# A change to a kernel

A Trainium2 kernel in Tile for eight cores. Each change is traced through the code before it is run; then its result is given, and at the end why.

## The inputs

From the reference program:

~~~python
D_MODEL = 2048
BATCH = 1
SEQ = 512
DEPTH = 1
GRID_W = 64
HEAD_DIM = 128
MIX_WIDTH = D_MODEL
NA_WIDTH = MIX_WIDTH // 2
DA_WIDTH = MIX_WIDTH - NA_WIDTH
NA_HEADS = NA_WIDTH // HEAD_DIM
DA_HEADS = DA_WIDTH // HEAD_DIM
DA_QK_DIM = HEAD_DIM // 2
NA_WIN_ROWS_MAX = 8
NA_WIN_COLS = 16
T5_BUCKETS = 32
T5_MAX_DIST = 128
D_FF = -(-8 * D_MODEL // (3 * 256)) * 256
Q_BLOCK = 128
EPS = 1e-6
PROJ_WIDTH = 3 * NA_WIDTH + 2 * DA_HEADS * 2 * DA_QK_DIM + DA_WIDTH
kernel_name = "hybrid_na_diffattn_adaln_block"
_drawn_inputs = setup_float32
def setup_float32(seed: int = 0) -> dict:
    key = jax.random.key(0)
    ks = jax.random.split(key, 20)
    f32 = jnp.float32
    D = D_MODEL
    nrm = lambda k, shape, s: jax.random.normal(k, shape, f32) * s
    return {
        "x": nrm(ks[0], (BATCH, SEQ, D), 1.0),
        "c": nrm(ks[1], (BATCH, D), 1.0),
        "w_ada": nrm(ks[2], (DEPTH, D, 6 * D), 0.5 * D ** -0.5),
        "b_ada": nrm(ks[3], (DEPTH, 6 * D), 0.01),
        "norm1_g": 1.0 + nrm(ks[4], (DEPTH, D), 0.02),
        "w_in": nrm(ks[5], (DEPTH, D, PROJ_WIDTH), D ** -0.5),
        "na_rpb": nrm(ks[6], (DEPTH, NA_HEADS, 2 * NA_WIN_ROWS_MAX - 1, 2 * NA_WIN_COLS - 1), 0.5),
        "na_out_g": 1.0 + nrm(ks[7], (DEPTH, NA_WIDTH), 0.02),
        "da_lambda": nrm(ks[8], (DEPTH, 4, DA_QK_DIM), 0.1),
        "da_subln_g": 1.0 + nrm(ks[9], (DEPTH, HEAD_DIM), 0.02),
        "t5_table": nrm(ks[10], (T5_BUCKETS, DA_HEADS), 0.5),
        "w_out": nrm(ks[11], (DEPTH, MIX_WIDTH, D), MIX_WIDTH ** -0.5),
        "norm2_g": 1.0 + nrm(ks[12], (DEPTH, D), 0.02),
        "w_gate": nrm(ks[13], (DEPTH, D, D_FF), D ** -0.5),
        "w_up": nrm(ks[14], (DEPTH, D, D_FF), D ** -0.5),
        "w_down": nrm(ks[15], (DEPTH, D_FF, D), D_FF ** -0.5),
        "final_g": 1.0 + nrm(ks[16], (D,), 0.02),
    }
def setup_float32(seed=0):
    import zlib
    import numpy as np
    out = dict(_drawn_inputs(seed))
    spreads = {}
    factors = {'b_ada': 3.978,
     'norm1_g': 8.0,
     'na_out_g': 8.0,
     'da_lambda': 5.745,
     'da_subln_g': 8.0,
     't5_table': 2.825,
     'norm2_g': 8.0,
     'final_g': 2.906}
    for name, (base, spread) in spreads.items():
        noise = np.random.default_rng([zlib.crc32(name.encode()), seed]).standard_normal(out[name].shape)
        drawn = base * np.exp(spread * noise) if base else spread * noise
        out[name] = __import__('jax').numpy.asarray(drawn.astype(out[name].dtype))
    for name, factor in factors.items():
        out[name] = (out[name] * factor).astype(out[name].dtype)
    return out
def setup_inputs():
    return {k: jnp.asarray(v).astype(jnp.bfloat16) for k, v in setup_float32(0).items()}
~~~

## The kernel

This version passes the check below. Parts that the changes do not touch are left out, as marked.

~~~python
import concourse.bass as bass
from concourse import mybir
BF = mybir.dt.bfloat16
HF = mybir.dt.float16
F32 = mybir.dt.float32
AF = mybir.ActivationFunctionType
OP = mybir.AluOpType
AX = mybir.AxisListType
EPS = 1e-6
NEG = -1.0e30
ALL = ("core_a", "core_b", "hbm")
T5_STARTS = [(-511, 15), (-90, 14), (-63, 13), (-45, 12), (-31, 11), (-22, 10), (-15, 9), (-11, 8),
             (-7, 7), (-6, 6), (-5, 5), (-4, 4), (-3, 3), (-2, 2), (-1, 1), (0, 0), (1, 17), (2, 18),
             (3, 19), (4, 20), (5, 21), (6, 22), (7, 23), (8, 24), (12, 25), (16, 26), (23, 27),
             (32, 28), (46, 29), (64, 30), (91, 31), (512, -1)]
def input_shard_spec():
    return {
        "na_rpb": (None, ALL, None, None),
        "na_out_g": (None, ALL),
        "t5_table": (None, ALL),
        "w_out": (None, None, ALL),
        "norm2_g": (None, ALL),
        "w_gate": (None, None, ALL),
        "w_up": (None, None, ALL),
        "w_down": (None, None, ALL),
        "final_g": (ALL,),
    }
def kernel(tc, ins, outs):
    nc = tc.nc
    V, S, G, T, Y = nc.vector, nc.scalar, nc.gpsimd, nc.tensor, nc.sync
    cores = [list(range(8))]
    pid = Y.partition_id()
    out = outs[0][0]
    def dep(a, b, sync=True):
        if not sync:
            return
        tc.add_manual_dep(a.ins, b.ins.name, mybir.DependencyInfo(
            mybir.DependencyClass.Sync if sync else mybir.DependencyClass.NoSync,
            mybir.DependencyReason.DATA), reason="order")
    queue = []
    def load(dst, src, depth=4, after=None):
        i = Y.dma_start(out=dst, in_=src)
        if len(queue) >= depth:
            dep(i, queue[-depth])
        if after is not None:
            dep(i, after)
        queue.append(i)
        return i
    PEo = tc.manual_schedule()
    with (tc.sbuf_pool(name="sb", bufs=1) as sb,
          tc.psum_pool(name="ps", bufs=1) as ps,
          tc.tile_pool(name="dr", bufs=1, space=bass.MemoryType.DRAM) as dr,
          PEo):
        NB = {"pj": 3, "sc": 2, "tr": 2, "mi": 1}
        def bank(shape, dt, name, tag="mi"):
            return ps.tile(shape, dt, name=name, tag=tag, bufs=NB[tag])
        MA = sb.tile([128, 8, 2], F32, name="MA")
        MB = sb.tile([128, 8, 2], F32, name="MB")
        M2 = sb.tile([128, 8, 4], F32, name="M2")
        ODA = sb.tile([128, 8, 512], BF, name="ODA", tag="r6", bufs=2)
        ONA = sb.tile([128, 8, 512], BF, name="ONA", tag="r6", bufs=2)
        SNA = sb.tile([128, 512], BF, name="SNA")
        X2R = sb.tile([128, 2, 8, 2, 256], BF, name="X2R", tag="r7", bufs=1)
        S2R = sb.tile([128, 2, 256], BF, name="S2R")
        arena = sb.tile([128, 12736], BF, name="arena", tag="r5", bufs=1)
        apos = [0]
        def at(n, dt=HF):
            o = apos[0]
            apos[0] += n
            assert apos[0] <= 12736
            return arena[:, o:o + n].bitcast(dt)
        with tc.collective(replica_groups=cores, sems=14, stream="one",
                           shared_outs=[MA[:], MB[:], M2[:], ODA[:], ONA[:], SNA[:], X2R[:], S2R[:]]) as c1:
            S.preload_act_table_set("natural_log_exp_and_others")
            epsc = sb.tile([128, 1], F32, name="epsc")
            V.memset(epsc[:], EPS)
            def rsqrt(dst, src, scale=1.0, bias=None, tmp=None):
                tmp = dst if tmp is None else tmp
                S.activation(tmp, src, AF.Ln, scale=scale, bias=epsc[:] if bias is None else bias)
                S.activation(dst, tmp, AF.Exp, scale=-0.5)
            def gather(cc, k, dst, src, pat="R p f -> S p R f"):
                inc = cc.remote_dma_broadcast_einops(dst, src, remote_sem=cc.sems[k], repeat=pat)
                cc.wait_inc(cc.sems[k], inc, acquire=[dst])
            cg = sb.tile([32, 128], BF, name="cg")
            S.dma_start(out=cg[0:16, :], in_=ins["c"][0].rearrange("(k p) -> k p", p=128))
            S.dma_start(out=cg[16:32, :], in_=ins["norm1_g"][0].rearrange("(k p) -> k p", p=128))
            trow = sb.tile([1, 32], BF, name="trow")
            S.dma_start(out=trow[:], in_=ins["t5_table"][:, :].rearrange("a b -> b a"))
            grow = sb.tile([4, 128], BF, name="grow")
            rp = sb.tile([15, 31], BF, name="rp")
            S.dma_start(out=rp[:], in_=ins["na_rpb"][0, 0])
            wav = ins["w_ada"][0].rearrange("(k p) f -> p k f", p=128)
            poff = pid * 256 + (pid // 4) * 1024
            brow = sb.tile([2, 256], BF, name="brow")
            brow2 = sb.tile([4, 256], BF, name="brow2")
            ad1 = [sb.tile([128, 16, 256], BF, name=f"ad1{s}", tag="r4", bufs=2) for s in range(2)]
            winv = ins["w_in"][0].rearrange("(k p) f -> p k f", p=128)
            SEG = [3072, 4096, 5120, 0, 1024, 2048]
            wi = sb.tile([128, 16, 6, 128], BF, name="wi", tag="r1", bufs=1)
            def load_wi(k0, k1, segs, after=None):
                for s in segs:
                    load(wi[:, k0:k1, s, :], winv[:, k0:k1, bass.ds(pid * 128 + SEG[s], 128)],
                         after=after if s == segs[0] else None)
            def load_ad1(s, h, after=None):
                load(ad1[s][:, 8 * h:8 * h + 8], wav[:, 8 * h:8 * h + 8, bass.ds(poff + 1024 * s, 256)], after=after)
            mps = {}
            xa = sb.tile([128, 4, 2048], BF, name="xa", tag="r2", bufs=2)
            xn = sb.tile([128, 4, 2048], HF, name="xn", tag="r2", bufs=2)
            xv = ins["x"][0].rearrange("(t p) f -> p t f", p=128)
            for t in range(3):
                load(xa[:, t], xv[:, t])
            for s in range(2):
                Y.dma_start(out=brow[s:s + 1, :], in_=ins["b_ada"][:, bass.ds(poff + 1024 * s, 256)])
            load(xa[:, 3], xv[:, 3])
            load_ad1(0, 0)
            load_ad1(0, 1)
            load_wi(0, 4, range(3))
            load_wi(4, 6, range(3))
            lamt = sb.tile([128, 4, 64], BF, name="lamt")
            Y.dma_start(out=lamt[:].rearrange("p a b -> p (a b)"),
                        in_=ins["da_lambda"][:, :, :].rearrange("o a b -> o (a b)").to_broadcast([128, 256]))
            Y.dma_start(out=grow[0:2], in_=ins["norm2_g"][0].rearrange("(k p) -> k p", p=128))
            Y.dma_start(out=grow[2:3], in_=ins["na_out_g"][:, :])
            Y.dma_start(out=grow[3:4], in_=ins["da_subln_g"][:, :])
            Y.dma_start(out=brow2[:], in_=ins["b_ada"][0].rearrange("(s q) -> s q", s=6)[2:6, bass.ds(pid * 256, 256)])
            onesb = sb.tile([128, 128], BF, name="onesb")
            V.memset(onesb[:], 1.0)
            ident = sb.tile([128, 128], BF, name="ident")
            G.affine_select(out=ident[:], in_=onesb[:], pattern=[[-1, 128]], compare_op=OP.is_equal, fill=0.0,
                            base=0, channel_multiplier=1)
            id16 = sb.tile([128, 128], HF, name="id16")
# ... lines 132 to 134 left out
            flip = sb.tile([128, 128], BF, name="flip")
            G.affine_select(out=flip[:], in_=onesb[:], pattern=[[1, 128]], compare_op=OP.is_equal, fill=0.0,
                            base=-127, channel_multiplier=1)
            onef = sb.tile([128, 1], F32, name="onef")
            V.memset(onef[:], 1.0)
            rows_ = {}
            def rowsum(k, dst, sq_, n, nm, perm=None):
                pr = bank([128, n], F32, "pr" + nm, "tr")
                for j in range(len(sq_)):
                    T.matmul(pr[:], lhsT=onesb[:], rhs=sq_[j], start=(j == 0), stop=(j == len(sq_) - 1))
                row = sb.tile([1, n], BF, name="row" + nm, tag="row", bufs=1)
                if perm is None:
                    rows_[nm] = V.tensor_copy(out=row[:], in_=pr[0:1])
                else:
                    o_, i_ = row[:].rearrange("p (r h c) -> p r h c", r=8, h=8), pr[0:1].rearrange("p (h r c) -> p r h c", r=8, h=8)
                    V.tensor_copy(out=o_[:, 0:4], in_=i_[:, 0:4])
                    S.copy(out=o_[:, 4:8], in_=i_[:, 4:8])
                gather(c1, k, dst, row[:], "R p f -> S (R p) f")
            def spread(nm, rows, n):
                pb_ = bank([128, n], F32, "pb" + nm, "tr")
                T.matmul(pb_[:], lhsT=onesb[:], rhs=rows, start=True, stop=True)
                return pb_
            def gemv(dst, w, c0, k0=0, k1=16):
                for k in range(k0, k1):
                    T.matmul(dst, lhsT=w[:, k, c0:c0 + 128], rhs=cs[:, k:k + 1], start=(k == 0), stop=(k == 15))
            Fd = dr.tile([1, 1024], BF, name="Fd")
            Pd = dr.tile([15, 48], BF, name="Pd")
            EB = dr.tile([16, 15, 32], BF, name="EB")
            EA = dr.tile([2, 8, 15, 16], BF, name="EA")
            W5 = at(896, BF)
            tB = at(256, BF).rearrange("p (a b) -> p a b", a=8)
            tA = at(128, BF).rearrange("p (a b) -> p a b", a=8)
            BX = at(384, BF)
            BB, BA = BX[:, 0:256], BX[:, 256:384]
            pda, rda, eb, ea, fda = Pd[:], ins["na_rpb"][0, 0], EB[:], EA[:], Fd[:]
            def tables(n):
                if n == 0:
                    G.dma_start(out=Fd[:], in_=Fr[:])
                    G.dma_start(out=Pd[:], in_=PB[:])
                    for h in range(2):
                        G.dma_start(out=EA[h], in_=bass.AP(rda.tensor, rda.offset + 8 - 8 * h, [[1, 8], [31, 15], [1, 16]]))
                elif n == 1:
                    G.dma_start(out=W5, in_=bass.AP(fda.tensor, fda.offset, [[1, 128], [1, 896]]))
                    G.dma_start(out=EB[:], in_=bass.AP(pda.tensor, pda.offset, [[1, 16], [48, 15], [1, 32]]))
                    for h in range(2):
                        G.dma_start(out=tA[64 * h:64 * h + 64].rearrange("p a b -> p (a b)"),
                                    in_=bass.AP(ea.tensor, ea.offset + (1 - h) * 8 * 240, [[16, 8], [240, 8], [1, 128]]))
                else:
                    for h in range(2):
                        G.dma_start(out=tB[64 * h:64 * h + 64].rearrange("p a b -> p (a b)"),
                                    in_=bass.AP(eb.tensor, eb.offset + h * 8 * 480, [[32, 8], [480, 8], [1, 256]]))
            a1 = sb.tile([128, 16], F32, name="a1")
            def mod1(s):
                M = (MA, MB)[s]
                pm = bank([128, 2], F32, f"pm{s}")
                for h in range(2):
                    gemv(pm[:, h:h + 1], ad1[s], 128 * h)
                mp = sb.tile([128, 2], F32, name=f"mp{s}")
                mps[s] = V.tensor_tensor(out=mp[:], in0=pm[:], in1=bc1[:, :, s], op=OP.add)
                gather(c1, s, M[:], mp[:])
            def modulate(s):
                M = (MA, MB)[s]
                if s == 1:
                    mod_gain(s)
                for k in range(8):
                    kt = 8 * s + k
                    sh = M[:, k // 2, (k % 2):(k % 2) + 1]
                    if k % 4 == 3:
                        S.activation(xT[:, kt], xT[:, kt], AF.Identity, scale=a1[:, kt:kt + 1], bias=sh)
                    else:
                        V.tensor_scalar(out=xT[:, kt], in0=xT[:, kt], scalar1=a1[:, kt:kt + 1], scalar2=sh,
                                        op0=OP.mult, op1=OP.add)
            def mod_gain(s):
                M = (MA, MB)[s]
                V.scalar_tensor_tensor(out=a1[:, 8 * s:8 * s + 8], in0=M[:, 4:8, :].rearrange("p a b -> p (a b)"), scalar=1.0,
                                       in1=gn1[:, 8 * s:8 * s + 8], op0=OP.add, op1=OP.mult)
            xT = sb.tile([128, 16, 512], HF, name="xT", tag="r3", bufs=1)
            ms = sb.tile([128, 4, 2], F32, name="ms")
            rx = sb.tile([128, 4], F32, name="rx")
            CA = 1152
            def x_stat(t):
                S.activation(xn[:, t, 0:CA], xa[:, t, 0:CA], AF.Square, scale=2048.0 ** -0.5, accum_out=ms[:, t, 0:1])
                V.tensor_tensor_reduce(out=xn[:, t, CA:2048], in0=xa[:, t, CA:2048], in1=xa[:, t, CA:2048],
                                       scale=1.0 / 2048, scalar=EPS, op0=OP.mult, op1=OP.add, accum_out=ms[:, t, 1:2])
            def x_rs(t):
                rsqrt(rx[:, t:t + 1], ms[:, t, 0:1], bias=ms[:, t, 1:2])
            def x_tr(t):
                x_sc(t)
                x_tp(t)
            def x_sc(t):
                V.tensor_scalar(out=xn[:, t], in0=xa[:, t], scalar1=rx[:, t:t + 1], scalar2=None, op0=OP.mult)
            def x_tp(t, hs=(0, 1)):
                for h in hs:
                    pt = bank([128, 8, 128], HF, f"pt{t}{h}", (("tr", "sc"), ("tr", "sc"), ("pj", "pj"), ("pj", "sc"))[t][h])
                    for k in range(8):
                        T.transpose(pt[:, k], xn[:, t, (8 * h + k) * 128:(8 * h + k + 1) * 128], id16[:])
                    xp.append(pt)
            def x_ev(t):
                V.tensor_copy(out=xT[:, 0:8, 128 * t:128 * t + 128], in_=xp[2 * t][:])
                S.copy(out=xT[:, 8:16, 128 * t:128 * t + 128], in_=xp[2 * t + 1][:])
            xp = []
            def warm(n, nm):
                pw = bank([128, 512], F32, "pw" + nm)
                for _ in range(n):
                    T.matmul(pw[:], lhsT=ident[:], rhs=xa[:, 0, 0:512], start=True, stop=True)
# ... lines 240 to 246 left out
            ec = sb.tile([128, 16], F32, name="ec")
            S.activation(ec[:], pc[:, 0:16], AF.Exp, scale=-1.0)
            V.tensor_scalar(out=ec[:], in0=ec[:], scalar1=1.0, scalar2=None, op0=OP.add)
            V.reciprocal(out=ec[:], in_=ec[:])
            cs = sb.tile([128, 16], HF, name="cs")
            V.tensor_tensor(out=cs[:], in0=pc[:, 0:16], in1=ec[:], op=OP.mult)
            gn1 = sb.tile([128, 16], F32, name="gn1")
            V.tensor_copy(out=gn1[:], in_=pc[:, 16:32])
            Fr = sb.tile([1, 1024], BF, name="Fr", tag="row", bufs=1)
            for (s0, b), (s1, _) in zip(T5_STARTS[:-1], T5_STARTS[1:]):
                G.tensor_copy(out=Fr[:, s0 + 511:s1 + 511], in_=trow[:, b:b + 1].to_broadcast([1, s1 - s0]))
            G.memset(Fr[:, 1023:1024], 0.0)
            x_rs(1)
# ... lines 260 to 263 left out
            x_rs(2)
            pb1 = bank([128, 2, 2], F32, "pb1", "pj")
            for h in range(2):
                T.matmul(pb1[:, h], lhsT=brow[:, 128 * h:128 * h + 128], rhs=ident[0:2, 0:2], start=True, stop=True)
            x_sc(2)
            warm(1, "2")
            x_tp(2, (0,))
            bc1 = sb.tile([128, 2, 2], F32, name="bc1")
# ... lines 272 to 279 left out
            load_ad1(1, 1)
            load_wi(6, 8, range(3))
            load_wi(8, 12, range(3))
            load_wi(12, 16, range(3))
            for hh in range(2):
                load_wi(8 * hh, 8 * hh + 4, range(3, 6))
                load_wi(8 * hh + 4, 8 * hh + 8, range(3, 6))
            xo = sb.tile([128, 4, 256], BF, name="xo", tag="xo")
            load(xo[:], xv[:, :, bass.ds(pid * 256, 256)])
            ad2 = [sb.tile([128, 16, 512], BF, name="ad2a", tag="ffa"), sb.tile([128, 16, 256], BF, name="ad2b", tag="ffb")]
            def load_ad2(t, j, s):
                for h in range(2):
                    load(t[:, 8 * h:8 * h + 8, 256 * j:256 * j + 256], wav[:, 8 * h:8 * h + 8, bass.ds(pid * 256 + 2048 * s, 256)])
            load_ad2(ad2[0], 0, 2)
            load_ad2(ad2[0], 1, 4)
            load_ad2(ad2[1], 0, 3)
            x_tp(3)
            warm(2, "3")
            x_ev(2)
            PB = sb.tile([15, 48], BF, name="PB")
            V.memset(PB[:], NEG)
            V.tensor_copy(out=PB[:, 15:31], in_=rp[:, 7:23])
            tables(0)
            x_ev(3)
            mod_gain(0)
            hT = xT
            pqd, pkd = bank([128, 512], F32, "pqd", "pj"), bank([128, 512], F32, "pkd", "pj")
            pvd = bank([128, 4, 128], F32, "pvd", "pj")
            def dk(k0, k1):
                for k in range(k0, k1):
                    T.matmul(pqd[:], lhsT=wi[:, k, 0], rhs=hT[:, k], start=(k == 0), stop=(k == 15))
                    T.matmul(pkd[:], lhsT=wi[:, k, 1], rhs=hT[:, k], start=(k == 0), stop=(k == 15))
                    for t in range(4):
                        T.matmul(pvd[:, t], lhsT=hT[:, k, 128 * t:128 * t + 128], rhs=wi[:, k, 2], start=(k == 0 and t == 0),
                                 stop=(k == 15), skip_group_check=True)
            modulate(0)
            dk(0, 4)
# ... lines 317 to 321 left out
            wo = sb.tile([128, 16, 256], BF, name="wo", tag="r4", bufs=2)
            wov = ins["w_out"][0].rearrange("(k p) f -> p k f", p=128)
            for h in (1, 0):
                load(wo[:, 8 * h:8 * h + 8], wov[:, 8 * h:8 * h + 8])
            gu = [sb.tile([128, 5, 1408], BF, name=f"gu{q}", tag="r2", bufs=2) for q in range(2)]
            gu.append(sb.tile([128, 6, 1408], BF, name="gu2", tag="r1", bufs=1))
            wgv = ins["w_gate"][0].rearrange("(k p) f -> p k f", p=128)
            wuv = ins["w_up"][0].rearrange("(k p) f -> p k f", p=128)
            def load_gu(q, k0, n, depth):
                k = 5 * q + k0
                load(gu[q][:, k0:k0 + n, 0:704], wgv[:, k:k + n], depth, rows_.get("x0", rows_.get("xo0")))
                load(gu[q][:, k0:k0 + n, 704:1408], wuv[:, k:k + n], depth)
# ... lines 334 to 337 left out
            lm = sb.tile([128, 2, 64], F32, name="lm", tag="f1", bufs=3)
            lr = sb.tile([128, 2], F32, name="lr")
            V.tensor_tensor(out=lm[:], in0=lamt[:, 0:4:2], in1=lamt[:, 1:4:2], op=OP.mult)
            V.tensor_reduce(out=lr[:], in_=lm[:], axis=AX.X, op=OP.add)
            le = sb.tile([128, 2], F32, name="le")
            S.activation(le[:], lr[:], AF.Exp)
            nlam = sb.tile([128, 1], F32, name="nlam")
# ... lines 345 to 348 left out
            def unflip(t, c0, c1, e):
                pf = bank([128, c1 - c0], F32, f"pf{c0}", "tr")
                T.matmul(pf[:], lhsT=flip[:], rhs=t[:, c0:c1], start=True, stop=True)
                if e is V:
                    V.tensor_copy(out=t[:, c0:c1], in_=pf[:])
                else:
                    S.copy(out=t[:, c0:c1], in_=pf[:])
# ... lines 356 to 369 left out
            gcol = sb.tile([128, 4], F32, name="gcol")
            bc2 = sb.tile([128, 2, 4], F32, name="bc2")
            g08 = sb.tile([128, 1], F32, name="g08")
            def gcols():
                V.tensor_copy(out=gcol[:], in_=pg[:, 0:4])
                V.tensor_copy(out=bc2[:], in_=pg[:, 4:12].rearrange("p (h s) -> p h s", h=2))
                V.tensor_scalar(out=g08[:], in0=gcol[:, 3:4], scalar1=0.8, scalar2=None, op0=OP.mult)
# ... lines 377 to 379 left out
            od = sb.tile([128, 512], BF, name="od")
            nmx = sb.tile([128, 4, 2], F32, name="nmx")
            sm = sb.tile([128, 4, 2], F32, name="sm")
            def bias_max(s_, b, m):
                V.tensor_tensor_reduce(out=s_, in0=s_, in1=b, scale=-1.0, scalar=3.0e38, op0=OP.add, op1=OP.min, accum_out=m)
            def da_scores(qt):
                for m in range(2):
                    s_ = bank([128, 512], F32, f"sd{qt}{m}", "sc")
                    T.matmul(s_[:], lhsT=qd[:, m, 128 * qt:128 * qt + 128], rhs=kd, start=True, stop=True)
                    bias_max(s_[:], W5[:, 384 - 128 * qt:896 - 128 * qt], nmx[:, qt, m:m + 1])
                    S.activation(pbuf[m][qt % 2], s_[:], AF.Exp, scale=-1.0, bias=nmx[:, qt, m:m + 1], accum_out=sm[:, qt, m:m + 1])
            def da_diag(qt):
                d = dg[qt % 2]
                V.reciprocal(out=sm[:, qt], in_=sm[:, qt])
                V.tensor_scalar(out=d[:, 0], in0=id16[:], scalar1=sm[:, qt, 0:1], scalar2=None, op0=OP.mult)
                V.tensor_scalar(out=d[:, 1], in0=id16[:], scalar1=nlam[:], scalar2=sm[:, qt, 1:2], op0=OP.mult, op1=OP.mult)
            def da_mix(qt):
                d = dg[qt % 2]
                pt = bank([128, 4, 128], F32, f"ptd{qt}", "tr")
                first = None
                for k in range(4):
                    for m in range(2):
                        a = T.matmul(pt[:, k], lhsT=pbuf[m][qt % 2][:, 128 * k:128 * k + 128], rhs=d[:, m],
                                     start=(k == 0 and m == 0), stop=(m == 1), skip_group_check=True)
                        if first is None:
                            first = a
                        elif m == 0:
                            dep(a, first, False)
                S.copy(out=aT[:, :, 128 * qt:128 * qt + 128], in_=pt[:])
            obuf = [at(128) for _ in range(2)]
            ssd = sb.tile([128, 4], F32, name="ssd")
# ... lines 411 to 413 left out
            def da_out(qt):
                po = mi[:, 128 * (qt % 3):128 * (qt % 3) + 128]
                for k in range(4):
                    T.matmul(po, lhsT=aT[:, k, 128 * qt:128 * qt + 128], rhs=vd[:, k], start=(k == 0), stop=(k == 3),
                             skip_group_check=True)
                pos[qt] = po
            def da_sq(qt):
                S.activation(obuf[qt % 2], pos[qt], AF.Square, scale=128.0 ** -0.5, accum_out=ssd[:, qt:qt + 1])
                rsqrt(ssd[:, qt:qt + 1], ssd[:, qt:qt + 1])
            def da_fin(qt):
                ob = obuf[qt % 2]
                V.tensor_scalar(out=ob, in0=pos[qt], scalar1=ssd[:, qt:qt + 1], scalar2=None, op0=OP.mult)
            def da_tr(qt):
                ob = obuf[qt % 2]
                pt = bank([128, 128], HF, f"pto{qt}", "tr")
                T.transpose(pt[:], ob, id16[:])
                ots[qt] = pt
            def da_ev(qt):
                pt = ots[qt]
                V.tensor_scalar(out=od[:, 128 * qt:128 * qt + 128], in0=pt[:], scalar1=g08[:, 0:1], scalar2=None, op0=OP.mult)
            g1c = sb.tile([128, 2], F32, name="g1c")
            m2p = sb.tile([128, 4], F32, name="m2p")
            xTo = sb.tile([128, 2, 512], BF, name="xTo")
            mq = [(n, z) for n in (4, 5, 0, 1, 2, 3) for z in range(2)]
            def mod2(cnt):
                for _ in range(cnt):
                    n, z = mq.pop(0)
                    i, h = n // 2, n % 2
                    a, j = ((0, 0), (0, 1), (1, 0))[i]
                    gemv(pm2[:, n:n + 1], ad2[a], 256 * j + 128 * h, 8 * z, 8 * z + 8)
            def mod2_done():
                V.scalar_tensor_tensor(out=m2p[:, 0:2], in0=pm2[:, 2:4], scalar=1.0, in1=bc2[:, :, 2], op0=OP.add, op1=OP.add)
                V.tensor_tensor(out=m2p[:, 0:2], in0=m2p[:, 0:2], in1=gcol[:, 0:2], op=OP.mult)
                V.tensor_tensor(out=m2p[:, 2:4], in0=pm2[:, 4:6], in1=bc2[:, :, 1], op=OP.add)
            pqn, pkn = bank([128, 512], F32, "pqn", "pj"), bank([128, 512], F32, "pkn", "pj")
            pvn = bank([128, 512], F32, "pvn", "pj")
            kn_ = [0]
            def nk(n):
                for k in range(kn_[0], kn_[0] + n):
                    for p, s in ((pqn, 3), (pkn, 4), (pvn, 5)):
                        T.matmul(p[:], lhsT=wi[:, k, s], rhs=hT[:, k], start=(k == 0), stop=(k == 15))
                kn_[0] += n
            S.copy(out=vd, in_=pvd[:])
            da_scores(0)
            gcols()
            nk(4)
            for qt in range(4):
                da_diag(qt)
                if qt > 0:
                    da_fin(qt - 1)
                da_mix(qt)
                if qt > 0:
                    da_tr(qt - 1)
                    da_ev(qt - 1)
                if qt == 2:
                    gather(c1, 3, ODA[:, :, 0:256], od[:, 0:256])
                if qt < 3:
                    da_scores(qt + 1)
                    nk(1)
                    da_out(qt)
                    da_sq(qt)
                    nk((3, 3, 2)[qt])
            nk(1)
            mod2(2)
            da_out(3)
            qn = qd[:, 0]
            kn = at(512)
            vn = at(512).rearrange("p (a b) -> p a b", a=4)
            vnT = at(512)
            S.activation(qn.rearrange("p (h r c) -> p h r c", h=8, r=8), pqn[:].rearrange("p (r h c) -> p h r c", r=8, h=8),
                         AF.Copy, scale=128.0 ** -0.5)
            V.tensor_copy(out=kn.rearrange("p (h r c) -> p h r c", h=8, r=8),
                          in_=pkn[:].rearrange("p (r h c) -> p h r c", r=8, h=8))
            S.copy(out=vnT.rearrange("p (h r c) -> p h r c", h=8, r=8), in_=pvn[:].rearrange("p (r h c) -> p h r c", r=8, h=8))
            nmn = sb.tile([128, 4], F32, name="nmn")
            smn = sb.tile([128, 4], F32, name="smn")
            wd = [sb.tile([128, 11, 256], BF, name=f"wd{q}", tag=("r4" if q < 2 else "r6"), bufs=2) for q in range(4)]
            wdv = ins["w_down"][0]
            def load_wd(q):
                for R in (2 * q, 2 * q + 1):
                    z = R % 2
                    load(wd[q][:, 5 * z:5 * z + 5], wdv[704 * R:704 * R + 640].rearrange("(i p) f -> p i f", p=128))
                    load(wd[q][64 * z:64 * z + 64, 10], wdv[704 * R + 640:704 * R + 704])
            pnb = [at(256) for _ in range(4)]
            pTn = [at(256).rearrange("p (a b) -> p a b", a=2) for _ in range(4)]
            dgn = [at(128) for _ in range(4)]
            sns = [bank([128, 256], F32, f"sn{j}", "sc") for j in range(2)]
            s23 = bank([128, 2, 256], F32, "s23", "pj")
            sns += [s23[:, 0], s23[:, 1]]
            def na_scores(j):
                s_ = sns[j]
                if j == 0:
                    T.matmul(s_[0:64, 0:128], lhsT=qn[:, 0:64], rhs=kn[:, 0:128], start=True, stop=True)
                    T.matmul(s_[64:128, 0:128], lhsT=qn[:, 448:512], rhs=kn[:, 384:512], start=True, stop=True)
                else:
                    T.matmul(s_[:], lhsT=qn[:, 128 * j - 64:128 * j + 64], rhs=kn[:, 128 * j - 128:128 * j + 128],
                             start=True, stop=True, skip_group_check=True)
            def na_max(j):
                w = 128 if j == 0 else 256
                bias_max(sns[j][:, 0:w], BA if j == 0 else BB, nmn[:, j:j + 1])
            def na_exp(j):
                w = 128 if j == 0 else 256
                s_ = sns[j]
                S.activation(pnb[j][:, 0:w], s_[:, 0:w], AF.Exp, scale=-1.0, bias=nmn[:, j:j + 1], accum_out=smn[:, j:j + 1])
            def na_diag(j):
                V.reciprocal(out=smn[:, j:j + 2], in_=smn[:, j:j + 2])
                for z in (j, j + 1):
                    V.tensor_scalar(out=dgn[z], in0=id16[:], scalar1=smn[:, z:z + 1], scalar2=None, op0=OP.mult)
            def na_mix(j):
                w = 128 if j == 0 else 256
                pt = bank([128, 2, 128], F32, f"ptn{j}", ("tr", "sc", "sc", "tr")[j])
                for b in range(w // 128):
                    T.matmul(pt[:, b], lhsT=pnb[j][:, 128 * b:128 * b + 128], rhs=dgn[j], start=True, stop=True)
                if j % 2 == 0:
                    V.tensor_copy(out=pTn[j][:, 0:w // 128], in_=pt[:, 0:w // 128])
                else:
                    S.copy(out=pTn[j][:, 0:w // 128], in_=pt[:, 0:w // 128])
            sqn = sb.tile([128, 512], BF, name="sqn", tag="sq", bufs=2)
            def na_out(j):
                pT = pTn[j]
                if j == 0:
                    T.matmul(pon[:, 0:64], lhsT=vn[:, 0], rhs=pT[:, 0, 0:64], start=True, stop=True)
                    T.matmul(pon[:, 448:512], lhsT=vn[:, 3], rhs=pT[:, 0, 64:128], start=True, stop=True)
                else:
                    for b in range(2):
                        T.matmul(pon[:, 128 * j - 64:128 * j + 64], lhsT=vn[:, j - 1 + b], rhs=pT[:, b],
                                 start=(b == 0), stop=(b == 1))
            xos = {}
            def xown_pe(j):
                pt = bank([128, 4, 128], BF, f"pxo{j}", "sc")
                for t in range(4):
                    T.transpose(pt[:, t], xo[:, t, 128 * j:128 * j + 128], ident[:])
                xos[j] = pt
            def xown_ev(j):
                pt = xos[j]
                rows_[f"xo{j}"] = V.tensor_copy(out=xTo[:, j], in_=pt[:].rearrange("p a b -> p (a b)"))
            base = sb.tile([128, 2, 512], F32, name="base", tag="k4")
            pmd = {}
            def da_bmm(th, j, n=8):
                if (th, j) not in pmd:
                    pmd[th, j] = [bank([128, 256], F32, f"pmd{th}{j}", "pj"), 0]
                pd, r0 = pmd[th, j]
                for R in range(r0, r0 + n):
                    T.matmul(pd[:], lhsT=wo[:, 8 + R, 128 * j:128 * j + 128], rhs=ODA[:, R, 256 * th:256 * th + 256],
                             start=(R == 0), stop=(R == 7))
                pmd[th, j][1] += n
            def da_bev(th, j):
                V.scalar_tensor_tensor(out=base[:, j, 256 * th:256 * th + 256], in0=pmd[th, j][0][:], scalar=g1c[:, j:j + 1],
                                       in1=xTo[:, j, 256 * th:256 * th + 256], op0=OP.mult, op1=OP.add)
            na_scores(0)
            na_max(0)
            na_scores(1)
            na_max(1)
            na_scores(2)
            na_scores(3)
            na_max(2)
            na_max(3)
            for j in range(4):
                na_exp(j)
            pvt = bank([128, 4, 128], HF, "pvt", "tr")
            for b in range(4):
                T.transpose(pvt[:, b], vnT[:, 128 * b:128 * b + 128], id16[:])
            mod2(2)
            pon = bank([128, 512], F32, "pon", "pj")
            na_diag(0)
            da_bmm(0, 0, 4)
            na_mix(0)
            na_mix(1)
            S.copy(out=vn, in_=pvt[:])
            na_diag(2)
            da_bmm(0, 0, 2)
# ... lines 585 to 593 left out
            onp = sb.tile([128, 512], BF, name="onp")
            pn_nat = pon[:].rearrange("p (h r c) -> p r h c", h=8, r=8)
            on_nat = onp[:].rearrange("p (r h c) -> p r h c", r=8, h=8)
            V.tensor_scalar(out=on_nat[:, 0:4], in0=pn_nat[:, 0:4], scalar1=gcol[:, 2:3], scalar2=None, op0=OP.mult)
            gather(c1, 5, ONA[:, :, 0:256], onp[:, 0:256])
            da_fin(3)
            S.activation(sqn[:], pon[:], AF.Square)
            S.activation(on_nat[:, 4:8], pn_nat[:, 4:8], AF.Copy, scale=gcol[:, 2:3])
            da_bmm(0, 1, 5)
            da_tr(3)
            da_ev(3)
            rowsum(7, SNA[0:8], [sqn[:]], 512, "n", True)
            gather(c1, 4, ODA[:, :, 256:512], od[:, 256:512])
            gather(c1, 6, ONA[:, :, 256:512], onp[:, 256:512])
# ... lines 608 to 619 left out
            x2p = sb.tile([128, 2, 2, 256], BF, name="x2p")
            sqx = [sb.tile([128, 2, 256], BF, name=f"sqx{th}", tag="sq", bufs=2) for th in range(2)]
            x2ps, xg = {}, {}
            def na_proj(th, j):
                pd = bank([128, 256], F32, f"pmn{th}{j}", "pj")
                for R in range(8):
                    T.matmul(pd[:], lhsT=wo[:, R, 128 * j:128 * j + 128], rhs=ONA[:, R, 256 * th:256 * th + 256],
                             start=(R == 0), stop=(R == 7))
                x2ps[th, j] = pd
            def x2_mul(th, j):
                t_ = sb.tile([128, 256], F32, name=f"tm{th}{j}", tag="f1", bufs=3)
                V.scalar_tensor_tensor(out=t_[:], in0=x2ps[th, j][:], scalar=g1c[:, j:j + 1],
                                       in1=rn[:, 256 * th:256 * th + 256], op0=OP.mult, op1=OP.mult)
                xg[th, j] = t_
            def x2_add(th, j):
                V.tensor_tensor(out=x2p[:, th, j], in0=xg[th, j][:], in1=base[:, j, 256 * th:256 * th + 256], op=OP.add)
            def x2_sq(th, j):
                S.activation(sqx[th][:, j], x2p[:, th, j], AF.Square)
            def x2_send(th, j):
                gather(c1, 8 + 2 * th + j, X2R[:, th, :, j], x2p[:, th, j])
            def x2_sums(th):
                rowsum(12 + th, S2R[0:8, th], [sqx[th][:, 0], sqx[th][:, 1]], 256, f"x{th}")
            rn = sb.tile([128, 512], F32, name="rn")
# ... lines 643 to 670 left out
            ad2c = sb.tile([128, 16, 256], BF, name="ad2c", tag="r4", bufs=2)
            for h in range(2):
                load(ad2c[:, 8 * h:8 * h + 8], wav[:, 8 * h:8 * h + 8, bass.ds(pid * 256 + 2048 * 5, 256)])
            gfb = sb.tile([128, 256], BF, name="gfb")
            Y.dma_start(out=gfb[:], in_=ins["final_g"][:].rearrange("(o f) -> o f", o=1).to_broadcast([128, 256]))
            load_wd(0)
            r2s = [sb.tile([128, 256], HF, name=f"r2b{th}") for th in range(2)]
            def norm2(th):
                pb_ = spread(f"x{th}", S2R[:, th], 256)
                t_ = sb.tile([128, 256], F32, name=f"ln{th}", tag="f1", bufs=3)
                rsqrt(r2s[th][:], pb_[:], scale=1.0 / 2048, tmp=t_[:])
            h2 = sb.tile([128, 16, 512], BF, name="h2", tag="r3", bufs=1)
            KO = [0, 2, 1, 4, 3, 6, 5, 8, 7, 9, 10, 12, 14, 11, 13, 15]
            hts = {}
            def h2_tt(th, k):
                t_ = sb.tile([128, 256], BF, name=f"ht{th}{k}", tag="ht", bufs=3)
                V.tensor_tensor(out=t_[:], in0=X2R[:, th, k // 2, k % 2], in1=r2s[th][:], op=OP.mult)
                hts[k] = t_
            def h2_mod(th, k):
                o_ = h2[:, k, 256 * th:256 * th + 256]
                sc_, bi_ = M2[:, k // 2, k % 2:k % 2 + 1], M2[:, k // 2, 2 + k % 2:3 + k % 2]
                if (k // 2) % 2 == 1:
                    S.activation(o_, hts[k][:], AF.Identity, scale=sc_, bias=bi_)
                else:
                    V.tensor_scalar(out=o_, in0=hts[k][:], scalar1=sc_, scalar2=bi_, op0=OP.mult, op1=OP.add)
            def make_h2(th, i0=0, i1=16):
                for k in KO[i0:i1]:
                    h2_tt(th, k)
                    h2_mod(th, k)
# ... lines 700 to 714 left out
            g2b = sb.tile([128, 256], F32, name="g2b")
            for q in range(1, 4):
                load_wd(q)
            sdum = sb.tile([128, 1], F32, name="sdum")
            x2t = sb.tile([128, 4, 256], BF, name="x2t", tag="xo")
            def x2_tok(t):
                pt = bank([128, 2, 128], BF, f"px{t}", "tr")
                for j in range(2):
                    T.transpose(pt[:, j], x2p[:, t // 2, j, 128 * (t % 2):128 * (t % 2) + 128], ident[:])
                V.tensor_copy(out=x2t[:, t], in_=pt[:].rearrange("p a b -> p (a b)"))
            make_h2(0, 8, 16)
            gu5 = sb.tile([128, 16, 128], BF, name="gu5", tag="k4")
            def gu5_copy(q):
                n = gu[q].shape[1]
                for z in range(2):
                    G.tensor_copy(out=gu5[:, 5 * q:5 * q + n, 64 * z:64 * z + 64], in_=gu[q][:, :, 640 + 704 * z:704 + 704 * z])
            for j in range(2):
                x2_sq(1, j)
            def mm(pt, th, i, k):
                w = gu[min(k // 5, 2)][:, k - 5 * min(k // 5, 2)]
                r = h2[:, k, 256 * th:256 * th + 256]
                if i < 5:
                    a = T.matmul(pt[:, 0], lhsT=w[:, 128 * i:128 * i + 128], rhs=r, start=(k == KO[0]), stop=(k == KO[-1]))
                    b = T.matmul(pt[:, 1], lhsT=w[:, 704 + 128 * i:832 + 128 * i], rhs=r, start=False, stop=(k == KO[-1]),
                                 skip_group_check=True)
                    if k == KO[0]:
                        dep(b, a, False)
                else:
                    T.matmul(pt[:, 0], lhsT=gu5[:, k], rhs=r,
                             start=(k == KO[0]), stop=(k == KO[-1]))
# ... lines 745 to 756 left out
        FFa = [sb.tile([128, 4, 8, 256], BF, name="FFa0", tag="ffa")]
        FFb = [sb.tile([128, 17, 256], BF, name="FFb0", tag="ffb")]
        FF1 = sb.tile([128, 49, 256], BF, name="FF1", tag="r5", bufs=1)
        FFa.append(FF1[:, 0:32].rearrange("p (i r) f -> p i r f", i=4))
        FFb.append(FF1[:, 32:49])
        with tc.collective(replica_groups=cores, sems=12, stream="one", shared_outs=[FFa[0][:], FFb[0][:], FF1[:]]) as c2:
            def finish_ff(cc, k, pt, th, i):
                n = 128 if i < 5 else 64
                s_ = sb.tile([128, 256], BF, name=f"sl{th}{i}", tag="sl", bufs=2)
                S.activation(s_[0:n], pt[0:n, 0], AF.Silu)
                f_ = sb.tile([128, 256], BF, name=f"fp{th}{i}", tag=("fp", "ht")[i % 2], bufs=(2, 3)[i % 2])
# ... lines 768 to 770 left out
                else:
                    u_ = sb.tile([64, 256], F32, name=f"u{th}", tag="f1", bufs=3)
# ... lines 773 to 780 left out
            def rest(th, i):
                pt = bank([128, 2, 256], F32, f"gu{th}{i}", "sc" if i % 2 == 0 else "pj")
                for k in KO:
                    mm(pt, th, i, k)
                finish_ff(c2, 6 * th + i, pt, th, i)
# ... lines 786 to 789 left out
            g2c = sb.tile([128, 2], F32, name="g2c")
            V.tensor_tensor(out=g2c[:], in0=pgc[:], in1=bc2[:, :, 3], op=OP.add)
            g2d = sb.tile([128, 2, 128], HF, name="g2d")
# ... lines 793 to 803 left out
        FINS = sb.tile([128, 4136], F32, name="FIN", tag="r7", bufs=1)
        FIN = FINS[:, 0:3096].rearrange("p (t r f) -> p t r f", t=3, r=8)
        FIN3 = [FINS[:, 3096 + 520 * h:3616 + 520 * h].rearrange("p (r f) -> p r f", r=8) for h in range(2)]
        ot = sb.tile([128, 4, 2048], BF, name="ot", tag="r3", bufs=1)
        S.preload_act_table_set("natural_log_exp_and_others")
        with tc.collective(replica_groups=cores, sems=5, stream="one", shared_outs=[FINS[:]]) as c3:
            def down(pd, t, c0, c1):
                th, o = t // 2, 128 * (t % 2)
                n = 0
                for i in range(5):
                    for R in range(8):
                        a = FFa[th][:, i, R, o:o + 128] if i < 4 else FFb[th][:, R, o:o + 128]
                        T.matmul(pd, lhsT=a, rhs=wd[R // 2][:, 5 * (R % 2) + i, c0:c1], start=(n == 0), stop=False)
                        n += 1
                for q in range(4):
                    T.matmul(pd, lhsT=FFb[th][:, 9 + 2 * q, o:o + 128], rhs=wd[q][:, 10, c0:c1], start=False, stop=(q == 3))
            def x3_send(pd, t, c0, c1, dst, k):
                n = c1 - c0
                nm = f"{t}{c0}"
                t_ = sb.tile([128, n], F32, name="t1" + nm, tag="f1", bufs=3)
                V.tensor_tensor(out=t_[:], in0=pd, in1=g2b[:, c0:c1], op=OP.mult)
                x3 = sb.tile([128, n], F32, name="x3" + nm, tag="f1", bufs=3)
                V.tensor_tensor(out=x3[:], in0=t_[:], in1=x2t[:, t, c0:c1], op=OP.add)
                fp = sb.tile([128, n // 2 + 1], F32, name="fin" + nm, tag="fin", bufs=2)
                S.activation(t_[:], x3[:], AF.Square, accum_out=fp[:, n // 2:n // 2 + 1])
                i = V.tensor_tensor(out=fp[:, 0:n // 2].bitcast(BF), in0=x3[:], in1=gfb[:, c0:c1], op=OP.mult)
                gather(c3, k, dst, fp[:], "R p f -> S p R f")
                return i
            def row_scale(t, sums):
                ss = sb.tile([128, 2], F32, name=f"ss{t}")
                for h, v in enumerate(sums):
                    V.tensor_reduce(out=ss[:, h:h + 1], in_=v, axis=AX.XY, op=OP.add)
                rf = sb.tile([128, 1], F32, name=f"rf{t}")
                if len(sums) == 2:
                    V.tensor_tensor(out=ss[:, 0:1], in0=ss[:, 0:1], in1=ss[:, 1:2], op=OP.add)
                rsqrt(rf[:], ss[:, 0:1], scale=1.0 / 2048)
                return rf
            def full(t):
                pd = bank([128, 256], F32, f"pdn{t}", "pj")
                down(pd[:], t, 0, 256)
                return x3_send(pd[:], t, 0, 256, FIN[:, t], t)
            def half(h):
                pd = bank([128, 128], F32, f"pdn3{h}", "pj")
                down(pd[:], 3, 128 * h, 128 * h + 128)
                return x3_send(pd[:], 3, 128 * h, 128 * h + 128, FIN3[h], 3 + h)
            def norm(t):
                rf = row_scale(t, [FIN[:, t, :, 128:129]])
                V.tensor_scalar(out=ot[:, t].rearrange("p (r f) -> p r f", f=256),
                                in0=FIN[:, t, :, 0:128].bitcast(BF), scalar1=rf[:, 0:1], scalar2=None, op0=OP.mult)
            def store(t):
                return Y.dma_start(out=out[128 * t:128 * t + 128, :], in_=ot[:, t])
# ... lines 855 to 872 left out
~~~

## The check

Each version is built for the chip and then run in the instruction-level simulator with its race detector on. The run must end, and the outputs must be finite and agree with the reference within bounds. A version can fail by a data race, a semaphore race, a deadlock, NaN or inf, wrong values, a read of memory that it has not written, or a refusal by the build. The simulator fills memory that was never written with NaN and refuses most reads of bytes that still belong to an earlier tile. Tile gives a tile its slot at its first write; tiles of one tag take their slots in the order in which the code first writes them, while other ready work may be reordered; a deadlock over slots is found when the kernel is built. The race detector takes semaphore waits and drains, with what follows from them, as order. Queue order serves between TensorE's matmuls and transposes, except in the row-tile case below; on another engine it does not order a compute instruction's write after an earlier compute instruction's read, whatever the distance. It also counts as data races, when nothing orders them, two engines on one PSUM bank and 32-partition quadrant, reads included; two matmuls from different row tiles of one tiling mode into one bank and quadrant; and two Pool instructions in which different Q7 cores both read or both write the same 16 partitions, the cores being counted from each operand's start partition. A wait on an engine's compute instruction covers its earlier compute instructions. Most reads of SBUF or PSUM bytes last written under another tensor's name are refused, padding included.

## Change 1, to the kernel above

~~~diff
--- before.py
+++ after.py
@@ -116,13 +116,6 @@
             load_ad1(0, 1)
             load_wi(0, 4, range(3))
             load_wi(4, 6, range(3))
-            lamt = sb.tile([128, 4, 64], BF, name="lamt")
-            Y.dma_start(out=lamt[:].rearrange("p a b -> p (a b)"),
-                        in_=ins["da_lambda"][:, :, :].rearrange("o a b -> o (a b)").to_broadcast([128, 256]))
-            Y.dma_start(out=grow[0:2], in_=ins["norm2_g"][0].rearrange("(k p) -> k p", p=128))
-            Y.dma_start(out=grow[2:3], in_=ins["na_out_g"][:, :])
-            Y.dma_start(out=grow[3:4], in_=ins["da_subln_g"][:, :])
-            Y.dma_start(out=brow2[:], in_=ins["b_ada"][0].rearrange("(s q) -> s q", s=6)[2:6, bass.ds(pid * 256, 256)])
             onesb = sb.tile([128, 128], BF, name="onesb")
             V.memset(onesb[:], 1.0)
             ident = sb.tile([128, 128], BF, name="ident")
@@ -138,6 +131,8 @@
             onef = sb.tile([128, 1], F32, name="onef")
             V.memset(onef[:], 1.0)
             rows_ = {}
+            PB = sb.tile([15, 48], BF, name="PB")
+            V.memset(PB[:], NEG)
             def rowsum(k, dst, sq_, n, nm, perm=None):
                 pr = bank([128, n], F32, "pr" + nm, "tr")
                 for j in range(len(sq_)):
@@ -280,6 +275,13 @@
             load_ad1(1, 1)
             load_wi(6, 8, range(3))
             load_wi(8, 12, range(3))
+            lamt = sb.tile([128, 4, 64], BF, name="lamt")
+            Y.dma_start(out=lamt[:].rearrange("p a b -> p (a b)"),
+                        in_=ins["da_lambda"][:, :, :].rearrange("o a b -> o (a b)").to_broadcast([128, 256]))
+            Y.dma_start(out=grow[0:2], in_=ins["norm2_g"][0].rearrange("(k p) -> k p", p=128))
+            Y.dma_start(out=grow[2:3], in_=ins["na_out_g"][:, :])
+            Y.dma_start(out=grow[3:4], in_=ins["da_subln_g"][:, :])
+            Y.dma_start(out=brow2[:], in_=ins["b_ada"][0].rearrange("(s q) -> s q", s=6)[2:6, bass.ds(pid * 256, 256)])
             load_wi(12, 16, range(3))
             for hh in range(2):
                 load_wi(8 * hh, 8 * hh + 4, range(3, 6))
@@ -296,8 +298,6 @@
             x_tp(3)
             warm(2, "3")
             x_ev(2)
-            PB = sb.tile([15, 48], BF, name="PB")
-            V.memset(PB[:], NEG)
             V.tensor_copy(out=PB[:, 15:31], in_=rp[:, 7:23])
             tables(0)
             x_ev(3)
@@ -448,12 +448,26 @@
             pqn, pkn = bank([128, 512], F32, "pqn", "pj"), bank([128, 512], F32, "pkn", "pj")
             pvn = bank([128, 512], F32, "pvn", "pj")
             kn_ = [0]
-            def nk(n):
+            def nk(n, which="qkv"):
                 for k in range(kn_[0], kn_[0] + n):
-                    for p, s in ((pqn, 3), (pkn, 4), (pvn, 5)):
-                        T.matmul(p[:], lhsT=wi[:, k, s], rhs=hT[:, k], start=(k == 0), stop=(k == 15))
-                kn_[0] += n
+                    for p, s, c in ((pqn, 3, "q"), (pkn, 4, "k"), (pvn, 5, "v")):
+                        if c in which:
+                            T.matmul(p[:], lhsT=wi[:, k, s], rhs=hT[:, k], start=(k == 0), stop=(k == 15))
+                if "v" in which:
+                    kn_[0] += n
             S.copy(out=vd, in_=pvd[:])
+            qn = qd[:, 0]
+            kn = at(512)
+            vn = at(512).rearrange("p (a b) -> p a b", a=4)
+            vnT = at(512)
+            def na_scores(j):
+                s_ = sns[j]
+                if j == 0:
+                    T.matmul(s_[0:64, 0:128], lhsT=qn[:, 0:64], rhs=kn[:, 0:128], start=True, stop=True)
+                    T.matmul(s_[64:128, 0:128], lhsT=qn[:, 448:512], rhs=kn[:, 384:512], start=True, stop=True)
+                else:
+                    T.matmul(s_[:], lhsT=qn[:, 128 * j - 64:128 * j + 64], rhs=kn[:, 128 * j - 128:128 * j + 128],
+                             start=True, stop=True, skip_group_check=True)
             da_scores(0)
             gcols()
             nk(4)
@@ -461,6 +475,11 @@
                 da_diag(qt)
                 if qt > 0:
                     da_fin(qt - 1)
+                if qt == 3:
+                    S.activation(qn.rearrange("p (h r c) -> p h r c", h=8, r=8),
+                                 pqn[:].rearrange("p (r h c) -> p h r c", r=8, h=8), AF.Copy, scale=128.0 ** -0.5)
+                    V.tensor_copy(out=kn.rearrange("p (h r c) -> p h r c", h=8, r=8),
+                                  in_=pkn[:].rearrange("p (r h c) -> p h r c", r=8, h=8))
                 da_mix(qt)
                 if qt > 0:
                     da_tr(qt - 1)
@@ -472,18 +491,16 @@
                     nk(1)
                     da_out(qt)
                     da_sq(qt)
-                    nk((3, 3, 2)[qt])
-            nk(1)
+                    if qt < 2:
+                        nk(3)
+                    else:
+                        nk(3, "qk")
+            sns = [bank([128, 256], F32, f"sn{j}", ("sc", "sc", "pj", "pj")[j]) for j in range(4)]
+            for j in range(4):
+                na_scores(j)
+            nk(3, "v")
             mod2(2)
             da_out(3)
-            qn = qd[:, 0]
-            kn = at(512)
-            vn = at(512).rearrange("p (a b) -> p a b", a=4)
-            vnT = at(512)
-            S.activation(qn.rearrange("p (h r c) -> p h r c", h=8, r=8), pqn[:].rearrange("p (r h c) -> p h r c", r=8, h=8),
-                         AF.Copy, scale=128.0 ** -0.5)
-            V.tensor_copy(out=kn.rearrange("p (h r c) -> p h r c", h=8, r=8),
-                          in_=pkn[:].rearrange("p (r h c) -> p h r c", r=8, h=8))
             S.copy(out=vnT.rearrange("p (h r c) -> p h r c", h=8, r=8), in_=pvn[:].rearrange("p (r h c) -> p h r c", r=8, h=8))
             nmn = sb.tile([128, 4], F32, name="nmn")
             smn = sb.tile([128, 4], F32, name="smn")
@@ -497,17 +514,6 @@
             pnb = [at(256) for _ in range(4)]
             pTn = [at(256).rearrange("p (a b) -> p a b", a=2) for _ in range(4)]
             dgn = [at(128) for _ in range(4)]
-            sns = [bank([128, 256], F32, f"sn{j}", "sc") for j in range(2)]
-            s23 = bank([128, 2, 256], F32, "s23", "pj")
-            sns += [s23[:, 0], s23[:, 1]]
-            def na_scores(j):
-                s_ = sns[j]
-                if j == 0:
-                    T.matmul(s_[0:64, 0:128], lhsT=qn[:, 0:64], rhs=kn[:, 0:128], start=True, stop=True)
-                    T.matmul(s_[64:128, 0:128], lhsT=qn[:, 448:512], rhs=kn[:, 384:512], start=True, stop=True)
-                else:
-                    T.matmul(s_[:], lhsT=qn[:, 128 * j - 64:128 * j + 64], rhs=kn[:, 128 * j - 128:128 * j + 128],
-                             start=True, stop=True, skip_group_check=True)
             def na_max(j):
                 w = 128 if j == 0 else 256
                 bias_max(sns[j][:, 0:w], BA if j == 0 else BB, nmn[:, j:j + 1])
@@ -560,12 +566,8 @@
             def da_bev(th, j):
                 V.scalar_tensor_tensor(out=base[:, j, 256 * th:256 * th + 256], in0=pmd[th, j][0][:], scalar=g1c[:, j:j + 1],
                                        in1=xTo[:, j, 256 * th:256 * th + 256], op0=OP.mult, op1=OP.add)
-            na_scores(0)
             na_max(0)
-            na_scores(1)
             na_max(1)
-            na_scores(2)
-            na_scores(3)
             na_max(2)
             na_max(3)
             for j in range(4):
@@ -574,9 +576,9 @@
             for b in range(4):
                 T.transpose(pvt[:, b], vnT[:, 128 * b:128 * b + 128], id16[:])
             mod2(2)
-            pon = bank([128, 512], F32, "pon", "pj")
             na_diag(0)
             da_bmm(0, 0, 4)
+            pon = bank([128, 512], F32, "pon", "pj")
             na_mix(0)
             na_mix(1)
             S.copy(out=vn, in_=pvt[:])
~~~

### Trace

1. Hunks in order.
 - H1 removes `lamt` and five small Y DMAs (`lamt`, `grow[0:2]`, `grow[2:3]`, `grow[3:4]`, `brow2`) from before `onesb`.
 - H2 adds `PB` and its memset after `onef`.
 - H3 puts the five DMAs back between `load_wi(8, 12, range(3))` and `load_wi(12, 16, range(3))`.
 - H4 removes the old `PB` tile and memset before `tables(0)`.
 - H5 gives `nk` a `which` argument, and moves `qn`, `kn`, `vn`, `vnT` and `na_scores` up.
 - H6 moves the `qn` and `kn` evacuations into the loop at qt == 3, before `da_mix(3)`.
 - H7 splits the last projections: `nk(3, "qk")` at qt == 2, then four score tiles (`sc`, `sc`, `pj`, `pj`), four `na_scores`, and `nk(3, "v")`.
 - H8 drops the shared bank `s23`. H9 drops the later `na_scores` calls. H10 moves the `pon` tile() call below `da_bmm(0, 0, 4)`.

2. H1/H3: is a moved buffer read before its new write? `lamt` is read at `V.tensor_tensor(out=lm[:], in0=lamt[:, 0:4:2]`, well after H3. `grow` and `brow2` reach `gcols()` through `pg`, whose matmuls are not printed. `gcols` reads `pg[:, 0:4]` and `pg[:, 4:12]` far below H3. The printed `pb1` matmuls between the two places read `brow`, which is not moved. Lines 260-263 and 272-279 are left out, so nothing is claimed about them. No printed read precedes the new writes.

3. H3 on the Y queue: can the small DMAs now wait for ever behind a throttled load? A `load` depends on `queue[-depth]`, the fourth load before it. That is an earlier DMA on the same queue. The `load_wi(8, 12)` targets are fresh parts of `wi`, not waiting on any reader. `Y.dma_start` for the small ones is not appended to `queue`, so the chain's counting is unchanged. All edges point backwards, so no cycle arises. Sources and destinations are as they were, so the DMAs stay legal.

4. H2/H4: who writes `PB` before `tables(0)`? The Vector memset writes all 15x48, then `V.tensor_copy(out=PB[:, 15:31], in_=rp[:, 7:23])`, then `G.dma_start(out=Pd[:], in_=PB[:])`. The memset only comes earlier. `PB` has its own default tag, so no slot is taken from another tile. Closed by the unchanged copy and DMA order, with Tile tracking the overlap.

5. H5, the k count by hand. `nk(4)` does k 0..3, leaving `kn_` = 4. At qt 0, `nk(1)` does k 4 and `nk(3)` does 5..7, count 8. At qt 1, k 8 then 9..11, count 12. At qt 2, `nk(1)` does k 12, count 13. `nk(3, "qk")` runs range(13, 16) for `pqn` and `pkn` only, so both see stop at k == 15. As "v" is not in "qk", the count stays 13. Later `nk(3, "v")` runs 13..15 for `pvn`. Each of the three sums gets 16 terms once, with one start. Before, the qt == 2 trip ended with `nk(2)`, and a further `nk(1)` after the loop made 16; the totals agree.

6. H6: does writing `qn = qd[:, 0]` destroy data still needed? The readers of `qd` are `da_scores`, with `lhsT=qd[:, m, ...]`. `da_scores(3)` is issued in trip qt == 2 under `if qt < 3: da_scores(qt + 1)`. The `qn` activation comes in trip 3, so it is a write after earlier reads that Tile orders with a semaphore. No later printed call reads `qd` as the differential queries. `kn` is `at(512)`, an arena range of its own.

7. Do arena offsets shift? Between the old and new places of `kn`, `vn`, `vnT` no other `at` call stands: `pnb`, `pTn`, `dgn` follow both. `obuf` comes before both. The sequence and the total are unchanged.

8. Is `pqn` complete when ACT reads it? The activation follows `nk(3, "qk")` in the code, which ended at k 15. `pkn` likewise for the Vector copy. `pvn`, still open, is in another bank and is not read there. Thus the evacuations do not share a bank with the remaining writes.

9. H7, `pj` slots (three). `pqn`, `pkn`, `pvn` hold all three. The next first writes in code order are `sn2` in `na_scores(2)` and `sn3` in `na_scores(3)`. `pqn` and `pkn` are finished with after the qt == 3 evacuations, so two slots come free without `pvn`. Could TensorE stall there for ever? It waits on ACT's `qn` and Vector's `kn`. ACT's queue before `qn` holds the exps of qt 3 and `da_sq(2)`, needing `da_out(2)`, already issued on TensorE. Vector before `kn` holds `da_diag(3)` and `da_fin(2)`, which need the same. None needs `nk(3, "v")`, so no cycle.

10. `sc` slots (two). `sd30` and `sd31` are held until their exps, issued in trip 2. `sn0` and `sn1` then take them. The following `sc` users `ptn1`, `ptn2` wait for `na_exp(0)` and `na_exp(1)`, which stand earlier in ACT order than anything needing those tiles. No wait runs backwards.

11. H10, the rest of `pj`. The third free slot comes from `pvn`, after `S.copy(out=vnT...)`. `da_bmm(0, 0, 4)` writes `pmd00` first; `pon` is written later in `na_out`, so the tile() call's move does not change its first write. `sn2` and `sn3` end at `na_exp(2)` and `na_exp(3)`, issued before the `da_bmm`. They supply slots for `pon` and `pmd01`. Three live tiles at most: `pmd00`, `pon`, `pmd01`. Lines 585-593 are left out, so evacuation order there is not judged.

12. Accumulation flags. The Trainium skill's PSUM page says a starting matmul clears the bits of its whole bank and the quadrants it writes. `pvn` is open while `na_scores` starts groups in `sn0..sn3`. Those are separate `bank` tiles, and `pvn` is still live, so its bits stay. `sn0` gets two starts, at partitions 0-63 and 64-127, in different quadrants. `sn2` and `sn3` now have a bank each, where they shared one before. In `mi`, the order remains `da_out(2)`, `mod2(2)`, `da_out(3)`.

13. Bank conflicts: `na_max(0)` on Vector can run while TensorE does `nk(3, "v")`. Distinct banks, so the collision rule does not apply. `sns` is bound before the first call of `na_scores`, so the closure resolves. `na_max` reads `sns[j][:, 0:w]`: a tile is sliced as the old view was, 128 columns for j = 0, 256 otherwise, all written by `na_scores`.

14. Later read of `wi`: `nk(3, "v")` reads `wi[:, 13..15, 5]`. The tag `r1` successor `gu2` must wait on that release; the stretch between old and new last read prints no `load_gu` call, so no load of `gu2` slips in front through this change.

15. Weighing: no printed line yields a fault. The riskiest new access is `sn2`/`sn3` taking `pj` banks while `pvn` is still half summed. It is closed by the `qn` and `kn` evacuations at `if qt == 3`, which free exactly two slots, and by `kn_` staying at 13. The remaining doubt is the unprinted readers of `grow` and `brow2`. The forecast is a pass.

Verdict before the run: it passes the check (chance of passing: 87 in 100).

### Result

The version passed the check.

## Why change 1 passed

A near version read memory that it had not written, or went out of bounds:

~~~text
concourse.bass_interp.WorkerFailure: Worker process crashed during simulation: 1 (exit code 1), 2 (exit code 1), 3 (exit code 1), 4 (exit code 1), 5 (exit code 1), 6 (exit code 1), 7 (exit code 1), 8 (exit code 1)
Worker 1 raised RuntimeError: Attempt to read data for sbuf tensor arena_114 (id: 14) accessed memory that's uninitialized
(The other workers' errors are in this exception's `raised`, and on stderr.)
~~~

From that version to this one:

~~~diff
--- before.py
+++ after.py
@@ -476,4 +476,9 @@
                 if qt > 0:
                     da_fin(qt - 1)
+                if qt == 3:
+                    S.activation(qn.rearrange("p (h r c) -> p h r c", h=8, r=8),
+                                 pqn[:].rearrange("p (r h c) -> p h r c", r=8, h=8), AF.Copy, scale=128.0 ** -0.5)
+                    V.tensor_copy(out=kn.rearrange("p (h r c) -> p h r c", h=8, r=8),
+                                  in_=pkn[:].rearrange("p (r h c) -> p h r c", r=8, h=8))
                 da_mix(qt)
                 if qt > 0:
~~~

The place most easily broken is the new operand pair of `na_scores`. The change calls it straight after the loop, before `nk(3, "v")`, while `kn = at(512)` is fresh `arena` space and `qn = qd[:, 0]` is the differential queries' buffer. Something must fill `kn` first.

The lines at `if qt == 3:` do: the `V.tensor_copy` writes all 512 columns of `kn` from `pkn`, and the activation puts the scaled, permuted `pqn` into `qn`. Both follow `nk(3, "qk")`, which brings `pqn` and `pkn` to k == 15, and `da_scores(3)`, the last printed reader of `qd` as differential queries.

The near version lacks exactly those two instructions and stopped with `Attempt to read data for sbuf tensor arena_114 ... uninitialized`. The message names the tensor, not the instruction; but of what the two missing instructions write, only `kn` is fresh `arena` space, and its first printed reader is `na_scores(0)`, at `kn[:, 0:128]`. `qn` would not be caught this way, since `qd` had been written already.

The rule comes from the check: a version can fail by a read of memory that it has not written. Tile orders a read after a recorded write; it cannot supply a missing one. The bank side holds too: the same two evacuations release `pqn` and `pkn`, the two `pj` slots that `sn2` and `sn3` take while `pvn` is still summing.

On a chip. No chip run of this version is shown, and a pass in the simulator leaves that open.

The trace in hindsight. The forecast was right. Step 6, with steps 5 and 8, decided it: `qn` is rewritten after `da_scores(3)`, and `pqn` and `pkn` end at k 15 before the evacuations. Step 6 called `kn` "an arena range of its own" but did not say that the moved copy is its only printed writer before `na_scores`, the point the near run turned on; step 15 credited the copies mainly with freeing slots. The recount of `nk` agrees: 4, 8, 12, 13, then 16 for q and k, and 13 to 16 for v. Steps 2, 3 and 11 rested partly on left-out lines; the pass settles the doubt about readers of `grow` and `brow2` for the simulator only.

To carry over. When consumers of a buffer are moved earlier in an interleaved schedule, check that the instruction filling that buffer moved ahead of them too, above all where the buffer is a fresh slice of a shared arena that nothing else has written.
